# A change to a kernel

A Trainium2 kernel in raw Bass for eight cores. Each change is traced through the code before it is run; then its result is given, and at the end why.

## The inputs

From the reference program:

~~~python
D_MODEL = 1024
BATCH = 32
SEQ = 2048
DEPTH = 1
MIX_WIDTH = D_MODEL
POOL_WIDTH = MIX_WIDTH // 2
POOL_WINDOWS = (2, 4, 8, 16)
POOL_GROUPS = len(POOL_WINDOWS)
POOL_CH = POOL_WIDTH // POOL_GROUPS
SGU_WIDTH = MIX_WIDTH - POOL_WIDTH
SGU_HEADS = 4
SGU_HD = SGU_WIDTH // SGU_HEADS
CHUNK = 128
IN_COLS = POOL_WIDTH + 2 * SGU_WIDTH
D_FF = int(math.ceil((8 * D_MODEL / 3) / 256) * 256)
LN_EPS = 1e-5
DEEPNORM_ALPHA = float((2.0 * DEPTH) ** 0.25)
DEEPNORM_BETA = float((8.0 * DEPTH) ** -0.25)
kernel_name = "hybrid_pool_sgu_deepnorm_layer"
def setup_inputs(seed: int = 0) -> dict:
    key = jax.random.key(seed)
    ks = jax.random.split(key, 16)
    f32 = jnp.float32
    def nrm(k, shape, scale):
        return jax.random.normal(k, shape, f32) * scale
    return {
        "x": jax.random.normal(ks[0], (BATCH, SEQ, D_MODEL), f32),
        "w_in": nrm(ks[1], (DEPTH, D_MODEL, IN_COLS), D_MODEL ** -0.5),
        "pool_w": nrm(ks[2], (DEPTH, POOL_GROUPS, POOL_CH, POOL_CH), POOL_CH ** -0.5),
        "pool_scale": 1.0 + nrm(ks[3], (DEPTH, POOL_WIDTH), 0.1),
        "sgu_ln_g": 1.0 + nrm(ks[4], (DEPTH, SGU_WIDTH), 0.01),
        "sgu_ln_b": nrm(ks[5], (DEPTH, SGU_WIDTH), 0.01),
        "sgu_w": nrm(ks[6], (DEPTH, SGU_HEADS, CHUNK, CHUNK), CHUNK ** -0.5),
        "sgu_b": 1.0 + nrm(ks[7], (DEPTH, SGU_HEADS, CHUNK), 0.01),
        "w_out": nrm(ks[8], (DEPTH, MIX_WIDTH, D_MODEL), MIX_WIDTH ** -0.5 * DEEPNORM_BETA),
        "ln1_g": 1.0 + nrm(ks[9], (DEPTH, D_MODEL), 0.01),
        "ln1_b": nrm(ks[10], (DEPTH, D_MODEL), 0.01),
        "w_gate_up": nrm(ks[11], (DEPTH, D_MODEL, 2 * D_FF), D_MODEL ** -0.5),
        "w_down": nrm(ks[12], (DEPTH, D_FF, D_MODEL), D_FF ** -0.5 * DEEPNORM_BETA),
        "ln2_g": 1.0 + nrm(ks[13], (DEPTH, D_MODEL), 0.01),
        "ln2_b": nrm(ks[14], (DEPTH, D_MODEL), 0.01),
    }
~~~

## The kernel

This version passes the check below. Parts that the changes do not touch are left out, as marked.

~~~python
import numpy as np
from contextlib import ExitStack
import concourse.bass as bass
import concourse.mybir as mybir
from concourse.bass_utils import run_bass_kernel_spmd
F32 = mybir.dt.float32
F16 = mybir.dt.float16
AF = mybir.ActivationFunctionType
ALU = mybir.AluOpType
N_CORES = 8
D = 1024
SEQ = 2048
TOK = 4 * SEQ
T = 1024
NT = TOK // T
LAST = NT - 1
DFF = 2816
NJ = DFF // 128
NH = NJ // 2
ALPHA = float(2.0 ** 0.25)
# ... lines 21 to 25 left out
    def up(self, event):
        self.value += self.step
        self.when[event] = self.value
        return self.sem, self.step
    def at(self, event):
        return self.sem, self.when.get(event, 1)
class Banks:
    def __init__(self, full, free):
        self.full, self.free, self.bank = full, free, {}
    def room(self, b):
        return self.free[b].sem, self.full[b].value
    def fill(self, b, event):
        self.bank[event] = b
        return self.full[b].up(event)
    def filled(self, event):
        return self.full[self.bank.get(event, 0)].at(event)
    def empty(self, event):
        return self.free[self.bank.get(event, 0)].sem, 1
    def emptied(self, event):
        b = self.bank.get(event, 0)
        return self.free[b].sem, self.full[b].at(event)[1]
class Waits:
    def __init__(self, engine):
        self.engine, self.passed = engine, {}
    def wait_ge(self, sem, value):
        if value > self.passed.get(id(sem), 0):
            self.passed[id(sem)] = value
            self.engine.wait_ge(sem, value)
class Rehearsal:
    def then_inc(self, sem, step):
        return self
    def wait_ge(self, sem, value):
        return self
# ... lines 59 to 61 left out
    tensor_tensor_scan = tensor_copy = memset = bn_stats = bn_aggr = dma_start = same
# ... lines 63 to 68 stand in the diff
PLAIN = tuple((dh, k0, min(k0 + 2, NH)) for dh in range(2) for k0 in range(0, NH, 2))
KPARTS = ((0, 4), (4, 8), (8, 11))
TR_ORDER = (0, 4, 1, 5, 2, 6, 3, 7)
HEAD = ((1, 0), (2, 0), (1, 1), (2, 1), (6, 0), (6, 1), (5, 0), (7, 0), (1, 2), (3, 0), (4, 0), (2, 2),
        (5, 1), (7, 1), (6, 2), (3, 1), (4, 1))
HB = {"B11": 0, "B21": 1, "B22": 2, "T1": 3, "T2": 4, "T3": 5, "T4": 6}
A_HALF = NJ * 1024
A11, A12, A21, A22, E1 = 0, NH * 1024, A_HALF, A_HALF + NH * 1024, 12288
# ... lines 77 to 88 stand in the diff
            if 0 <= c - dj < NJ:
                yield name, c - dj
def build_nc():
    nc = bass.Bass("TRN2", target_bir_lowering=False)
    def din(name, shape):
        return nc.dram_tensor(name, list(shape), F32, kind="ExternalInput").ap()
    x_d = din("x", [TOK, D])
# ... lines 96 to 116 left out
    out_d = nc.dram_tensor("out", [TOK, D], F32, kind="ExternalOutput").ap()
# ... lines 118 to 121 left out
    with ExitStack() as es:
        def sb(name, shape, dt):
            return es.enter_context(nc.sbuf_tensor("sb_" + name, list(shape), dt))
        aR = sb("a", [128, 2 * NJ * 512], F16)
        hT = sb("hT", [128, 7 * 2048], F16)
        H = sb("h", [128, 12, D], F32)
        M = sb("mix", [128, 8, T], F16)
        XS = sb("xs", [128, 8192], F16)
        ring = sb("ring", [128, 7 * 2048], F16)
# ... lines 131 to 137 left out
        g1T = sb("g1T", [128, 8], F32)
        b1T = sb("b1T", [128, 8], F32)
# ... lines 140 to 145 left out
        st = sb("st", [128, 24, 8], F32)
        stv = sb("stv", [128, 8, 12], F32)
        junk = sb("junk", [128, D], F16)
        ps = es.enter_context(nc.psum_tensor("ps", [128, 8, 512], F32))
# ... lines 150 to 153 left out
        def landed(name):
            return signal(name, 16)
        banks = Banks([signal(f"bank{b}_full") for b in range(8)], [signal(f"bank{b}_free") for b in range(8)])
        plain_used = signal("plain_weights_used")
        ring_in = [landed(f"ring{s}_loaded") for s in range(7)]
        ring_cast = [landed(f"ring{s}_cast") for s in range(7)]
        gu_cast = [[landed(f"gu{s}_cast{p}") for p in range(2)] for s in range(4)]
# ... lines 161 to 168 stand in the diff
        in_out = [landed(f"win{c}_stored") for c in range(6)]
        wout_out = [landed(f"wout{q}_stored") for q in range(4)]
        prep_in = [landed(f"prep{i}_loaded") for i in range(2)]
# ... lines 172 to 174 left out
        a_gu = signal("act_gate_up")
# ... lines 176 to 181 left out
        v_gu = signal("dve_gate_up")
        v_sgu = signal("dve_gated")
        v_asum = signal("dve_hidden_sums")
# ... lines 185 to 191 left out
        def fv(region, byte_lo, n):
            return region[:, byte_lo // 2: byte_lo // 2 + 2 * n].bitcast(F32)
        def hv(region, byte_lo, n):
            return region[:, byte_lo // 2: byte_lo // 2 + n]
# ... lines 196 to 199 left out
        z16 = [hv(aR, i * 2048, D) for i in range(4)] + [hv(hT, 24576, D), hv(hT, 26624, D), hv(aR, A_HALF, D),
                                                        hv(aR, A_HALF + 2048, D)]
        Xh = [XS[:, h * 4096:(h + 1) * 4096].rearrange("p (k t) -> p k t", k=8) for h in range(2)]
        foldW = hv(hT, 20480, 4096).rearrange("p (d g c) -> p d g c", d=2, g=4)
# ... lines 204 to 209 stand in the diff
            return ring[:, s * 3584 + i * 512: s * 3584 + (i + n) * 512]
        def hTv(n, k0=0, k1=4):
            return hT[:, HB[n] * 2048 + k0 * 512: HB[n] * 2048 + k1 * 512]
# ... lines 213 to 219 left out
        def tensor(e):
            w = Waits(e)
            turn = [0]
            def next_bank():
                turn[0] += 1
                return (turn[0] - 1) % 8
# ... lines 226 to 239 left out
            def channels(mt, kind, c, half):
# ... lines 241 to 244 left out
                w.wait_ge(*x_in[half * 2 + 1].at(mt))
                wv = rw(IN_SLOT[chunk]).rearrange("p (k c) -> p k c", k=8)
                for k in range(8):
# ... lines 248 to 256 stand in the diff
                pv = ps[:, bank, :].bitcast(F16)
                for q in range(4):
                    ins = e.transpose(pv[:, q * 128:(q + 1) * 128], z16[half * 4 + q][:, k * 128:(k + 1) * 128], ident[:])
                ins.then_inc(*banks.fill(bank, ("tr", mt, half, k)))
# ... lines 261 to 278 left out
            def input_stage(mt, prev):
# ... lines 280 to 289 left out
                done = 0
                for n in range(16):
                    channels(mt, "xp" if n < 8 else "u", n % 8 // 2, n % 2)
                    if mt == 0 and n == 11:
                        setup()
# ... lines 295 to 301 stand in the diff
                w.wait_ge(*v_set.at("wsT"))
                w.wait_ge(*banks.room(bank))
                for q in range(4):
                    ins = e.matmul(ps[:, bank, q * 128:(q + 1) * 128], lhsT=zv[:, half * 4 + q, h * 128:(h + 1) * 128],
                                   rhs=wsT[:, h, :], start=True, stop=True, skip_group_check=True)
                ins.then_inc(*banks.fill(bank, ("sg", mt, h, half)))
            def output_stage(mt):
# ... lines 309 to 315 stand in the diff
                    if mt == 0:
                        for g in range(4):
# ... lines 318 to 335 stand in the diff
                w.wait_ge(*banks.room(bank))
# ... lines 337 to 348 left out
                for k in range(4):
                    ins = e.matmul(ps[:, bank, :], lhsT=wv[:, k, :], rhs=h[:, k, :], start=first and k == 0, stop=k == 3,
                                   skip_group_check=True)
# ... lines 352 to 397 stand in the diff
                        bank = PLAIN_BANKS[b]
                        if k0 == 0:
                            w.wait_ge(*banks.room(bank))
# ... lines 401 to 418 left out
            for mt in range(NT):
                down = plain_down_stage() if mt == 0 else down_stage(mt)
# ... lines 421 to 433 stand in the diff
                w.wait_ge(*banks.filled(("v", mt, b)))
# ... lines 435 to 449 left out
            def transposed(mt, half, n):
                k = TR_ORDER[n]
                key = ("tr", mt, half, k)
                w.wait_ge(*banks.filled(key))
                w.wait_ge(*const_in["g1T"].at(0))
                w.wait_ge(*const_in["b1T"].at(0))
                to = ("B11", "T3")[half] if k < 4 else ("B21", "B22")[half]
                pv = ps[:, banks.bank.get(key, 0), :].bitcast(F16)
                e.activation(out=hTv(to, k % 4, k % 4 + 1), in_=pv[:, 0:512], func=AF.Identity, scale=g1T[:, k:k + 1],
                             bias=b1T[:, k:k + 1]).then_inc(*banks.empty(key))
# ... lines 460 to 466 stand in the diff
                w.wait_ge(*p_rstd.at((1, mt, b // 4)))
# ... lines 468 to 474 stand in the diff
                    for g in range(4):
                        key = ("fold", dh, g)
                        w.wait_ge(*banks.filled(key))
                        e.activation(out=foldW[:, dh, g, :], in_=ps[:, banks.bank.get(key, 0), :],
                                     func=AF.Copy).then_inc(*banks.empty(key))
            def input_stage(mt, prev):
                for b in range(8):
                    v_gelu(mt, b)
                    if prev is not None and 1 <= b <= 4:
                        normalise(prev, b + 3)
                done = 0
                for n in range(16):
                    (xp_copy if n < 8 else u_gelu)(mt, n % 8 // 2, n % 2)
                    if mt == 0 and n == 11:
                        folded()
                    if prev is not None and n >= 3:
                        for _ in range(1 if n < 9 else 2):
                            if done < 16:
                                transposed(prev, done // 8, done % 8)
                                done += 1
            def output_stage(mt):
                for b in range(4):
                    square(1, mt, b, (mt % 2) * 8 + b)
                for b in range(4):
# ... lines 499 to 524 stand in the diff
                            w.wait_ge(*banks.emptied(("gu", mt, j - 2, 7)))
                        e.activation(out=s4, in_=ps[:, bank, :], func=AF.Copy).then_inc(*banks.empty(key))
                    elif name == 3:
                        w.wait_ge(*banks.filled(key))
# ... lines 529 to 534 stand in the diff
            input_stage(0, None)
            output_stage(0)
            input_stage(1, 0)
# ... lines 538 to 553 stand in the diff
                w.wait_ge(*const_in["sguw"].at(0))
                w.wait_ge(*const_in["mask"].at(0))
# ... lines 556 to 577 left out
            def pooled(mt, g):
# ... lines 579 to 591 left out
                if not odd:
                    e.tensor_copy(out=ylast[:, g:g + 1], in_=yv[:, T - 1:T]).then_inc(*v_pool.up(("last", mt, g)))
                    w.wait_ge(*const_in["cw"].at(0))
                    e.tensor_tensor(out=yv[:, 0:16], in0=yv[:, 0:16], in1=cw[:, g, :],
                                    op=ALU.mult).then_inc(*v_pool.up(("start", mt, g)))
# ... lines 597 to 604 stand in the diff
                            w.wait_ge(*banks.emptied(("tr", mt, 1, k)))
                    elif n in ("T2", "T4"):
                        w.wait_ge(*v_tsum.at((mt, "T1" if n == "T2" else "T2", a)))
                    if n == "T4":
                        w.wait_ge(*banks.filled(("tr", mt, 1, 7)))
                    e.tensor_tensor(out=hTv(n, a, a + 2), in0=hTv(x, a, a + 2), in1=hTv(y, a, a + 2),
                                    op=ALU.subtract).then_inc(*v_tsum.up((mt, n, a)))
            def gated(mt, h, half):
# ... lines 613 to 622 left out
                w.wait_ge(*banks.emptied(key))
                w.wait_ge(*banks.emptied(("u", mt, h, half)))
# ... lines 625 to 631 stand in the diff
                                       op1=ALU.add, **accum).then_inc(*banks.empty(key))
            def mean(of, mt, b, row, keys):
                for key in keys:
                    w.wait_ge(*banks.emptied(key))
# ... lines 636 to 642 stand in the diff
                w.wait_ge(*const_in["b1B" if of == 1 else "b2B"].at(0))
# ... lines 644 to 655 stand in the diff
                for b in bs:
                    yield from affine(of, mt, b)
            def input_stage(mt, prev, spare):
# ... lines 659 to 672 left out
                    bias_table()
# ... lines 674 to 681 stand in the diff
                    row = (mt % 2) * 8 + b
                    if dh == 0:
                        w.wait_ge(*rows_in[row_slot(mt, b)].at((mt, b)))
                    residual(mt, b, dh, ("out", mt, b, dh), ALPHA, row)
                    if dh == 1:
                        mean(1, mt, b, row, [("out", mt, b, 0), ("out", mt, b, 1)])
                    next(spare, None)
# ... lines 689 to 703 left out
            def down_sums(k):
# ... lines 705 to 708 left out
                e.tensor_tensor(out=prep(k, 5), in0=prep(k, 2), in1=prep(k, 4), op=ALU.subtract).then_inc(*v_prep.up((k, 5)))
# ... lines 710 to 737 stand in the diff
                        w.wait_ge(*banks.emptied(("gu", mt, j, 7)))
                        e.tensor_tensor(out=a2, in0=a2, in1=l2, op=ALU.mult).then_inc(*v_gu.up(("a2", mt, j)))
# ... lines 740 to 747 left out
                        e.tensor_tensor(out=a1, in0=a1, in1=l1, op=ALU.mult).then_inc(*v_gu.up(("a1", mt, j)))
# ... lines 749 to 764 left out
            def down_stage(mt):
# ... lines 766 to 788 left out
                for i in range(4):
                    w.wait_ge(*banks.emptied(("dn", mt, 4, i)))
# ... lines 791 to 803 stand in the diff
                for dh in range(2):
# ... lines 805 to 817 left out
            input_stage(1, 0, nothing)
            for mt in range(NT):
# ... lines 820 to 832 stand in the diff
                    for _ in chain(late, affines(2, mt, range(4))):
                        pass
        def gpsimd(e):
            w = Waits(e)
            def rstd(of, mt, b0):
# ... lines 838 to 882 left out
            def load_gate_up(j):
# ... lines 884 to 891 left out
                e.dma_start(out=blk(s, 0, 2), in_=w_gu_d[j, :, 0:1024]).then_inc(*gu_cast[s][0].up((0, j)))
# ... lines 893 to 901 stand in the diff
                    w.wait_ge(*banks.filled(("dn", 0, PLAIN[g - 7][0], 7)))
# ... lines 903 to 947 left out
            for mt in range(NT):
# ... lines 949 to 957 left out
                elif mt + 2 < NT:
                    w.wait_ge(*v_gu.at(("a1", mt, NJ - 1)))
                    w.wait_ge(*banks.filled(("dn", mt, PHASES[2], 0)))
                    load_x(mt + 2, 0)
# ... lines 962 to 969 stand in the diff
# ... lines 970 to 973 left out
        def sync(e):
# ... lines 975 to 977 left out
            def load_row(mt, b):
                s = row_slot(mt, b)
                if mt == 0:
                    w.wait_ge(*banks.filled(("xp", 0, b // 2, b % 2)))
                elif mt == 1 and b < 4:
                    w.wait_ge(*banks.filled(("out", 0, 7, 1)))
                    w.wait_ge(*wout_out[1].at(0))
                    w.wait_ge(*wout_out[3].at(0))
# ... lines 986 to 1000 stand in the diff
            def load_in(mt, c):
# ... lines 1002 to 1007 left out
                else:
                    w.wait_ge(*banks.filled(("out", mt - 1, 7, 1 if c == 3 else 0)))
# ... lines 1010 to 1037 stand in the diff
                e.dma_start(out=rw(s, 0, (k1 - k0) * 512),
                            in_=scr_dn[DN_BLOCK[PHASES[at]], :, k0 * 512:k1 * 512]).then_inc(*ring_in[s].up(("dn", mt, i)))
            def gate_up_room(mt, j):
                if j >= 4:
                    w.wait_ge(*banks.filled(("gu", mt, j - 4, 4)))
                elif mt < LAST:
# ... lines 1044 to 1053 stand in the diff
                        w.wait_ge(*gu_out[s][2].at((1, j - 4)))
# ... lines 1055 to 1106 left out
            for mt in range(NT):
# ... lines 1108 to 1127 left out
                elif 1 < mt < LAST:
                    for b in range(4):
# ... lines 1130 to 1141 stand in the diff
                        load_in(mt + 2, 0)
# ... lines 1143 to 1150 stand in the diff
                            load_in(mt + 2, c)
# ... lines 1152 to 1163 left out
        for engine in (tensor, scalar, vector, gpsimd, sync):
# ... lines 1165 to 1242 left out
~~~

## The check

Each version is built for the chip and then run in the instruction-level simulator with its race detector on. The run must end, and the outputs must be finite and agree with the reference within bounds. A version can fail by a data race, a semaphore race, a deadlock, NaN or inf, wrong values, a read of memory that it has not written, or a refusal by the build. The simulator fills memory that was never written with NaN and refuses most reads of bytes that still belong to an earlier tile.

## Change 1, to the kernel above

~~~diff
--- before.py
+++ after.py
@@ -63,6 +63,7 @@
 IN_SLOT = {0: 1, 1: 2, 4: 3, 5: 4, 2: 5, 3: 6}
 OUT_SLOT = (4, 5, 6, 0)
 PHASES = (0, 1, 4, 5, 3, 6, 2)
+ROWS_LAST = (3, 0, 1, 2)
 DN_BLOCK = {0: 0, 1: 1, 2: 2, 5: 3, 3: 4, 4: 5, 6: 6}
 XB, YB = (5, 6, 7, 4), (0, 1, 2, 3)
 PLAIN_BANKS = (5, 6, 7, 4, 0, 1, 2, 3)
@@ -77,12 +78,26 @@
 XP_O, XP_W, Y_O = 12288, 1280, 8192
 U_O, Z_O = A_HALF + 14336, A_HALF + 6144
 S1O, S2O, S4O, SL1O, SL2O = 0, 4096, 8192, 12288, 14336
-def dn_slot(i):
-    return (4 + i) % 7
+def plain_slot(g):
+    return (4 + g) % 7
+def dn_slot(mt, i):
+    if mt == LAST - 1:
+        return i % 3 + (0 if i // 3 % 2 else 4)
+    return (i if mt == LAST else 4 + i) % 7
+def out_slot(mt, q):
+    return 3 + q if mt == LAST else OUT_SLOT[q]
+def dn_before(mt, i):
+    return max([p for p in range(i) if dn_slot(mt, p) == dn_slot(mt, i)], default=None)
 def row_slot(mt, b):
-    return b if b >= 4 or mt % 2 == 0 else 8 + b
-def gu_order():
-    for name, j in HEAD:
+    if b >= 4:
+        return b + 8 if mt == LAST else b
+    return b if mt % 2 == 0 else 8 + b
+def gu_slot(mt, j):
+    return (j + (2 if mt == LAST else 0)) % 4
+def ring_columns(mt, s):
+    return [j for j in range(NJ - 4, NJ) if gu_slot(mt, j) * 3584 < (s + 1) * 2048 and (gu_slot(mt, j) + 1) * 3584 > s * 2048]
+def gu_order(done=0):
+    for name, j in HEAD[done:]:
         yield name, j
     for c in range(3, NJ + 1):
         for name, dj in ((1, 0), (5, 1), (2, 0), (7, 1), (6, 0), (3, 1), (4, 1)):
@@ -161,8 +176,8 @@
         gu_in = [[landed(f"gu{s}_loaded{p}") for p in range(2)] for s in range(4)]
         gu_out = [[landed(f"gu{s}_stored{p}") for p in range(4)] for s in range(4)]
         x_in = [landed(f"x{i}_loaded") for i in range(4)]
-        rows_in = [landed(f"row{s}_loaded") for s in range(12)]
-        rows_out = [landed(f"row{s}_stored") for s in range(12)]
+        rows_in = [landed(f"row{s}_loaded") for s in range(16)]
+        rows_out = [landed(f"row{s}_stored") for s in range(16)]
         const_in = {n: landed("const_" + n) for n in (
             "ident", "sgT", "scaleT", "cw", "g1T", "b1T", "sguw", "mask", "sb", "bs", "poolw", "outp", "outs",
             "g1B", "b1B", "g2B", "b2B")}
@@ -204,6 +219,13 @@
         wsg = H[:, 8:10, :].rearrange("p a c -> p (a c)").bitcast(F16).rearrange("p (d h c) -> p d h c", d=2, h=4)
         woutp = H[:, 10:12, :].rearrange("p a c -> p (a c)").bitcast(F16)
         poolw16 = hv(hT, 9216, 512)
+        Mflat = M[:].rearrange("p k t -> p (k t)")
+        Xrows = XS[:].bitcast(F32).rearrange("p (b c) -> p b c", b=4)
+        def hrow(mt, b):
+            s = row_slot(mt, b)
+            return H[:, s, :] if s < 12 else Xrows[:, s - 12, :]
+        def scratch(mt):
+            return Mflat if mt == LAST else XS
         def rw(s, lo=0, hi=2048):
             return ring[:, s * 2048 + lo: s * 2048 + hi]
         def blk(s, i, n=1):
@@ -248,9 +270,8 @@
                     ins = e.matmul(ps[:, bank, :], lhsT=wv[:, k, (c % 2) * 128:(c % 2) * 128 + 128], rhs=Xh[half][:, k, :],
                                    start=k == 0, stop=k == 7, skip_group_check=True)
                 ins.then_inc(*banks.fill(bank, (kind, mt, c, half)))
-            def transposes(mt, half, n):
+            def transposes(mt, half, n, bank):
                 k = TR_ORDER[n]
-                bank = next_bank()
                 w.wait_ge(*banks.room(bank))
                 w.wait_ge(*const_in["ident"].at(0))
                 w.wait_ge(*a_z.at((mt, half * 4 + 3)))
@@ -295,7 +316,7 @@
                     if prev is not None and n >= 3:
                         for _ in range(1 if n < 9 else 2):
                             if done < 16:
-                                transposes(prev, done // 8, done % 8)
+                                transposes(prev, done // 8, done % 8, next_bank())
                                 done += 1
             def gate(mt, half, h, bank):
                 w.wait_ge(*v_z.at((mt, half * 4 + 3)))
@@ -309,7 +330,7 @@
                 turn[0] = 0
                 for n in range(16):
                     dh, b = n // 4 % 2, n // 8 * 4 + n % 4
-                    bank = next_bank()
+                    bank = YB[n % 4] if mt == LAST else next_bank()
                     w.wait_ge(*banks.room(bank))
                     w.wait_ge(*v_sgu.at((mt, 3, b // 4)))
                     w.wait_ge(*v_pool.at((mt, 3)))
@@ -318,18 +339,18 @@
                             w.wait_ge(*banks.emptied(("fold", dh, g)))
                         w.wait_ge(*const_in["outs"].at(0))
                     else:
-                        w.wait_ge(*ring_in[OUT_SLOT[dh * 2]].at(("out", mt, dh * 2)))
-                        w.wait_ge(*ring_in[OUT_SLOT[dh * 2 + 1]].at(("out", mt, dh * 2 + 1)))
+                        w.wait_ge(*ring_in[out_slot(mt, dh * 2)].at(("out", mt, dh * 2)))
+                        w.wait_ge(*ring_in[out_slot(mt, dh * 2 + 1)].at(("out", mt, dh * 2 + 1)))
                     for k in range(8):
                         if mt == 0:
                             wk = foldW[:, dh, k, :] if k < 4 else wsg[:, dh, k - 4, :]
                         else:
-                            wk = rw(OUT_SLOT[dh * 2 + k // 4], (k % 4) * 512, (k % 4) * 512 + 512)
+                            wk = rw(out_slot(mt, dh * 2 + k // 4), (k % 4) * 512, (k % 4) * 512 + 512)
                         ins = e.matmul(ps[:, bank, :], lhsT=M[:, k, b * 128:(b + 1) * 128], rhs=wk, start=k == 0,
                                        stop=k == 7, skip_group_check=True)
                     ins.then_inc(*banks.fill(bank, ("out", mt, b, dh)))
             def product(mt, name, j):
-                s = j % 4
+                s = gu_slot(mt, j)
                 i, of, bank, first = {1: (0, "B11", j % 3, True), 2: (1, "B21", 4, True), 6: (2, "T2", j % 3, False),
                                       5: (3, "T1", j % 3, False), 7: (4, "T3", 3, True), 3: (6, "B22", j % 3, False),
                                       4: (5, "T4", 3, False)}[name]
@@ -352,46 +373,62 @@
                 ins.then_inc(*banks.fill(bank, ("gu", mt, j, name)))
             def gate_up_stage(mt, down):
                 gated = 0
-                for name, j in gu_order():
+                for name, j in gu_order(4 if mt == LAST else 0):
                     product(mt, name, j)
                     if name in (2, 3) and mt < LAST and gated < 8 and j + (name == 3) >= 3:
                         gate(mt + 1, gated // 4, gated % 4, 5 + gated % 3)
                         gated += 1
                     if j + (name not in (1, 2, 6)) == NJ:
                         next(down)
-            def down_phase(mt, at):
+            def down_chain(mt, at, i, k0, k1):
                 prod = PHASES[at]
                 of = {0: (aR, A11), 1: (aR, A12), 4: (aR, A11), 5: (aR, A21), 3: (hT, E1), 6: (aR, A22), 2: (aR, A12)}[prod]
-                fill = XB if at % 2 == 0 else YB
+                bank = (XB if at % 2 == 0 else YB)[i]
                 first = at in (0, 1, 3)
-                for k0, k1 in KPARTS if at == 0 else ((0, NH),):
-                    for i in range(4):
-                        bank = fill[i]
-                        if k0 == 0:
-                            w.wait_ge(*banks.room(bank))
-                        if at == 0:
-                            w.wait_ge(*v_gu.at(("a1", mt, k1 - 1)))
-                        elif at == 1:
-                            w.wait_ge(*v_gu.at(("a1", mt, NJ - 1)))
-                        elif at == 5:
-                            w.wait_ge(*v_gu.at(("a2", mt, NJ - 1)))
-                        else:
-                            w.wait_ge(*v_asum.at((mt, prod)))
-                        for k in range(k0, k1):
-                            if k % 4 == 0:
-                                w.wait_ge(*ring_in[dn_slot(at * 3 + k // 4)].at(("dn", mt, at * 3 + k // 4)))
-                            ins = e.matmul(ps[:, bank, :], lhsT=hv(of[0], of[1] + k * 1024 + i * 256, 128),
-                                           rhs=rw(dn_slot(at * 3 + k // 4), (k % 4) * 512, (k % 4 + 1) * 512),
-                                           start=first and k == 0, stop=k == NH - 1, skip_group_check=True)
-                        if k1 == NH:
-                            ins.then_inc(*banks.fill(bank, ("dn", mt, prod, i)))
-                        yield
+                if k0 == 0:
+                    w.wait_ge(*banks.room(bank))
+                if at == 0:
+                    w.wait_ge(*v_gu.at(("a1", mt, k1 - 1)))
+                elif at == 1:
+                    w.wait_ge(*v_gu.at(("a1", mt, NJ - 1)))
+                elif at == 5:
+                    w.wait_ge(*v_gu.at(("a2", mt, NJ - 1)))
+                else:
+                    w.wait_ge(*v_asum.at((mt, prod)))
+                for k in range(k0, k1):
+                    s = dn_slot(mt, at * 3 + k // 4)
+                    if k % 4 == 0:
+                        w.wait_ge(*ring_in[s].at(("dn", mt, at * 3 + k // 4)))
+                    ins = e.matmul(ps[:, bank, :], lhsT=hv(of[0], of[1] + k * 1024 + i * 256, 128),
+                                   rhs=rw(s, (k % 4) * 512, (k % 4 + 1) * 512),
+                                   start=first and k == 0, stop=k == NH - 1, skip_group_check=True)
+                if k1 == NH:
+                    ins.then_inc(*banks.fill(bank, ("dn", mt, prod, i)))
             def down_stage(mt):
-                for at in range(7):
-                    yield from down_phase(mt, at)
+                for at in range(6 if mt == LAST - 1 else 7):
+                    for k0, k1 in KPARTS if at == 0 else ((0, NH),):
+                        for i in range(4):
+                            down_chain(mt, at, i, k0, k1)
+                            yield
+            def last_boundary():
+                output_stage(LAST)
+                for i in ROWS_LAST:
+                    down_chain(LAST - 1, 6, i, 0, NH)
+                    if i == 3:
+                        for n in range(8):
+                            transposes(LAST, 0, n, YB[n % 4])
+                    elif i < 2:
+                        if i == 1:
+                            for n in range(4):
+                                transposes(LAST, 1, n, (2, 3, 5, 6)[n])
+                        product(LAST, 1, i)
+                        product(LAST, 2, i)
+                        if i == 1:
+                            for n in range(4, 8):
+                                transposes(LAST, 1, n, (2, 3, 5, 6)[n - 4])
             def plain_down_stage():
                 for g, (dh, k0, k1) in enumerate(PLAIN):
-                    s = dn_slot(g)
+                    s = plain_slot(g)
                     n = k1 - k0
                     rv = rw(s, 0, n * 1024).rearrange("p (k b c) -> p k b c", k=n, b=2)
                     for b in range(8):
@@ -421,13 +458,11 @@
                 gate_up_stage(mt, down)
                 for _ in down:
                     pass
-                if mt < LAST:
+                if mt + 2 < NT:
                     output_stage(mt + 1)
-                    if mt + 2 < NT:
-                        input_stage(mt + 2, mt + 1)
-                    else:
-                        for n in range(16):
-                            transposes(mt + 1, n // 8, n % 8)
+                    input_stage(mt + 2, mt + 1)
+                elif mt < LAST:
+                    last_boundary()
         def scalar(e):
             w = Waits(e)
             def v_gelu(mt, b):
@@ -460,7 +495,7 @@
             def square(of, mt, b, row):
                 w.wait_ge(*v_mean.at((of, mt, b)))
                 w.wait_ge(a_sq.sem, a_sq.value)
-                e.activation(out=junk[:], in_=H[:, row_slot(mt, b), :], func=AF.Square, bias=st[:, row, 2:3],
+                e.activation(out=junk[:], in_=hrow(mt, b), func=AF.Square, bias=st[:, row, 2:3],
                              accum_out=st[:, row, 3:4]).then_inc(*a_sq.up((of, mt, b)))
             def normalise(mt, b):
                 row = (mt % 2) * 8 + b
@@ -468,7 +503,7 @@
                 if mt == 0:
                     for q in range(4):
                         w.wait_ge(*wout_out[q].at(0))
-                e.activation(out=z16[b], in_=H[:, row_slot(mt, b), :], func=AF.Identity, scale=st[:, row, 5:6],
+                e.activation(out=z16[b], in_=hrow(mt, b), func=AF.Identity, scale=st[:, row, 5:6],
                              bias=st[:, row, 6:7]).then_inc(*a_z.up((mt, b)))
             def folded():
                 for dh in range(2):
@@ -499,26 +534,31 @@
                     normalise(mt, b)
                 for b in range(4, 8):
                     square(1, mt, b, (mt % 2) * 8 + b)
+            def gate_copy(mt, j):
+                key = ("gu", mt, j, 1)
+                w.wait_ge(*banks.filled(key))
+                if j >= 2:
+                    w.wait_ge(*a_gu.at(("l1", mt, j - 2)))
+                e.activation(out=fv(scratch(mt), S1O + j % 2 * 2048, 512), in_=ps[:, j % 3, :],
+                             func=AF.Copy).then_inc(*banks.empty(key))
             def gate_up_stage(mt):
-                for name, j in gu_order():
+                for name, j in gu_order(4 if mt == LAST else 0):
                     q = j % 2
                     bank = j % 3
-                    s1, s2, s4 = fv(XS, S1O + q * 2048, 512), fv(XS, S2O + q * 2048, 512), fv(XS, S4O + q * 2048, 512)
-                    l1, l2 = hv(XS, SL1O + q * 1024, 512), hv(XS, SL2O + q * 1024, 512)
+                    s1, s2, s4 = fv(scratch(mt), S1O + q * 2048, 512), fv(scratch(mt), S2O + q * 2048, 512), fv(scratch(mt), S4O + q * 2048, 512)
+                    l1, l2 = hv(scratch(mt), SL1O + q * 1024, 512), hv(scratch(mt), SL2O + q * 1024, 512)
                     key = ("gu", mt, j, name)
                     if name == 1:
-                        w.wait_ge(*banks.filled(key))
-                        e.activation(out=s1, in_=ps[:, bank, :], func=AF.Copy).then_inc(*banks.empty(key))
-                    elif name == 2:
-                        w.wait_ge(*banks.emptied(key))
-                        if j >= 2:
-                            w.wait_ge(*v_gu.at(("a1", mt, j - 2)))
-                        e.activation(out=l1, in_=s1, func=AF.Silu).then_inc(*a_gu.up(("l1", mt, j)))
+                        gate_copy(mt, j)
                     elif name == 6:
                         w.wait_ge(*banks.filled(key))
                         if j >= 2:
                             w.wait_ge(*banks.emptied(("gu", mt, j - 2, 4)))
                         e.activation(out=s2, in_=ps[:, bank, :], func=AF.Copy).then_inc(*banks.empty(key))
+                        w.wait_ge(*banks.emptied(("gu", mt, j, 2)))
+                        if j >= 2:
+                            w.wait_ge(*v_gu.at(("a1", mt, j - 2)))
+                        e.activation(out=l1, in_=s1, func=AF.Silu).then_inc(*a_gu.up(("l1", mt, j)))
                     elif name == 5:
                         w.wait_ge(*banks.filled(key))
                         if j >= 2:
@@ -529,6 +569,18 @@
                         if j >= 2:
                             w.wait_ge(*v_gu.at(("a2", mt, j - 2)))
                         e.activation(out=l2, in_=ps[:, bank, :], func=AF.Silu).then_inc(*banks.empty(key))
+                        if mt == LAST and 1 <= j <= 4:
+                            squares2(LAST - 1, (j - 1,))
+            def last_boundary():
+                output_stage(LAST)
+                for b in range(4, 8):
+                    normalise(LAST, b)
+                gate_copy(LAST, 0)
+                transposed(LAST, 1, 0)
+                transposed(LAST, 1, 2)
+                gate_copy(LAST, 1)
+                transposed(LAST, 1, 4)
+                transposed(LAST, 1, 6)
             def squares2(mt, bs):
                 for b in bs:
                     square(2, mt, b, 16 + b)
@@ -538,16 +590,13 @@
             for mt in range(NT):
                 gate_up_stage(mt)
                 squares2(mt, range(4, 8))
-                squares2(mt, range(4))
-                if mt < LAST:
+                if mt == LAST - 1:
+                    last_boundary()
+                else:
+                    squares2(mt, range(4))
+                if mt + 2 < NT:
                     output_stage(mt + 1)
-                    if mt + 2 < NT:
-                        input_stage(mt + 2, mt + 1)
-                    else:
-                        for b in range(4, 8):
-                            normalise(mt + 1, b)
-                        for n in range(16):
-                            transposed(mt + 1, n // 8, n % 8)
+                    input_stage(mt + 2, mt + 1)
         def vector(e):
             w = Waits(e)
             def setup():
@@ -597,8 +646,19 @@
                     w.wait_ge(*v_pool.at(("start", mt, g)))
                 e.scalar_tensor_tensor(out=M[:, g, :], in0=xp[:, g, 16:1040], scalar=-float(width), in1=yv, op0=ALU.mult,
                                        op1=ALU.add).then_inc(*v_pool.up((mt, g)))
-            def token_sums(mt, a):
-                for n, x, y in (("T1", "T3", "B11"), ("T2", "B22", "T1"), ("T3", "B22", "T3"), ("T4", "B21", "T2")):
+            def transposed(mt, half, n):
+                k = TR_ORDER[n]
+                key = ("tr", mt, half, k)
+                w.wait_ge(*banks.filled(key))
+                w.wait_ge(*const_in["g1T"].at(0))
+                w.wait_ge(*const_in["b1T"].at(0))
+                to = ("B11", "T3")[half] if k < 4 else ("B21", "B22")[half]
+                pv = ps[:, banks.bank.get(key, 0), :].bitcast(F16)
+                e.tensor_scalar(out=hTv(to, k % 4, k % 4 + 1), in0=pv[:, 0:512], scalar1=g1T[:, k:k + 1],
+                                scalar2=b1T[:, k:k + 1], op0=ALU.mult, op1=ALU.add).then_inc(*banks.empty(key))
+            def token_sums(mt):
+                for n, x, y, a in (("T1", "T3", "B11", 0), ("T2", "B22", "T1", 0), ("T1", "T3", "B11", 2), ("T2", "B22", "T1", 2),
+                                   ("T3", "B22", "T3", 0), ("T3", "B22", "T3", 2), ("T4", "B21", "T2", 0), ("T4", "B21", "T2", 2)):
                     if n == "T1":
                         for k in (a, a + 1, a + 4, a + 5):
                             w.wait_ge(*banks.emptied(("tr", mt, 0, k)))
@@ -625,7 +685,7 @@
                 e.tensor_tensor(out=mv, in0=mv, in1=uv[:, h, half * 512:half * 512 + 512],
                                 op=ALU.mult).then_inc(*v_sgu.up((mt, h, half)))
             def residual(mt, b, dh, key, scale, total_row):
-                hh = H[:, row_slot(mt, b), dh * 512:(dh + 1) * 512]
+                hh = hrow(mt, b)[:, dh * 512:(dh + 1) * 512]
                 accum = {} if total_row is None else {"accum_out": st[:, total_row, dh:dh + 1]}
                 w.wait_ge(*banks.filled(key))
                 e.scalar_tensor_tensor(out=hh, in0=hh, scalar=scale, in1=ps[:, banks.bank.get(key, 0), :], op0=ALU.mult,
@@ -636,7 +696,7 @@
                 e.tensor_scalar(out=st[:, row, 2:3], in0=st[:, row, 0:1], scalar1=st[:, row, 1:2], scalar2=-1.0 / D,
                                 op0=ALU.add, op1=ALU.mult).then_inc(*v_mean.up((of, mt, b)))
             def affine(of, mt, b):
-                s = row_slot(mt, b)
+                hh = hrow(mt, b)
                 row = 16 + b if of == 2 else (mt % 2) * 8 + b
                 gB, bB = (g1B, b1B) if of == 1 else (g2B, b2B)
                 w.wait_ge(*const_in["g1B" if of == 1 else "g2B"].at(0))
@@ -644,12 +704,12 @@
                 w.wait_ge(*a_sq.at((of, mt, b)))
                 if of == 1:
                     w.wait_ge(*a_z.at((mt, b)))
-                e.scalar_tensor_tensor(out=H[:, s, :], in0=H[:, s, :], scalar=st[:, row, 2:3], in1=gB[:], op0=ALU.add,
+                e.scalar_tensor_tensor(out=hh, in0=hh, scalar=st[:, row, 2:3], in1=gB[:], op0=ALU.add,
                                        op1=ALU.mult).then_inc(*v_aff.up(("half", of, mt, b)))
                 yield
                 w.wait_ge(*p_rstd.at((of, mt, b // 4)))
                 w.wait_ge(*v_aff.at(("half", of, mt, b)))
-                e.scalar_tensor_tensor(out=H[:, s, :], in0=H[:, s, :], scalar=st[:, row, 5:6], in1=bB[:], op0=ALU.mult,
+                e.scalar_tensor_tensor(out=hh, in0=hh, scalar=st[:, row, 5:6], in1=bB[:], op0=ALU.mult,
                                        op1=ALU.add).then_inc(*v_aff.up((of, mt, b)))
                 yield
             def affines(of, mt, bs):
@@ -674,8 +734,7 @@
                 for _ in spare:
                     pass
                 if prev is not None:
-                    token_sums(prev, 0)
-                    token_sums(prev, 2)
+                    token_sums(prev)
             def output_stage(mt, spare):
                 for n in range(16):
                     dh, b = n // 4 % 2, n // 8 * 4 + n % 4
@@ -710,28 +769,32 @@
                 e.tensor_tensor(out=prep(k, 3), in0=prep(k, 2), in1=prep(k, 3), op=ALU.subtract).then_inc(*v_prep.up((k, 3)))
                 w.wait_ge(*v_prep.at((k, 5)))
                 e.tensor_tensor(out=prep(k, 6), in0=prep(k, 1), in1=prep(k, 5), op=ALU.subtract).then_inc(*v_prep.up((k, 6)))
+            def gate_sum(mt, j):
+                key = ("gu", mt, j, 2)
+                s1 = fv(scratch(mt), S1O + j % 2 * 2048, 512)
+                w.wait_ge(*banks.filled(key))
+                w.wait_ge(*banks.emptied(("gu", mt, j, 1)))
+                e.tensor_tensor(out=s1, in0=ps[:, 4, :], in1=s1, op=ALU.add).then_inc(*banks.empty(key))
             def gate_up_stage(mt, spare):
                 if mt <= 1:
                     weight_sums(mt, 0)
                     weight_sums(mt, 1)
                 gates = 0
-                for name, j in gu_order():
+                for name, j in gu_order(4 if mt == LAST else 0):
                     q = j % 2
-                    s1, s2, s4 = fv(XS, S1O + q * 2048, 512), fv(XS, S2O + q * 2048, 512), fv(XS, S4O + q * 2048, 512)
-                    l1, l2 = hv(XS, SL1O + q * 1024, 512), hv(XS, SL2O + q * 1024, 512)
+                    s1, s2, s4 = fv(scratch(mt), S1O + q * 2048, 512), fv(scratch(mt), S2O + q * 2048, 512), fv(scratch(mt), S4O + q * 2048, 512)
+                    l1, l2 = hv(scratch(mt), SL1O + q * 1024, 512), hv(scratch(mt), SL2O + q * 1024, 512)
                     a1, a2 = av(0, j), av(1, j)
                     key = ("gu", mt, j, name)
                     if name == 2:
-                        w.wait_ge(*banks.filled(key))
-                        w.wait_ge(*banks.emptied(("gu", mt, j, 1)))
-                        e.tensor_tensor(out=s1, in0=ps[:, 4, :], in1=s1, op=ALU.add).then_inc(*banks.empty(key))
+                        gate_sum(mt, j)
                     elif name == 7:
                         w.wait_ge(*banks.filled(key))
                         w.wait_ge(*banks.emptied(("gu", mt, j, 5)))
                         e.tensor_tensor(out=a2, in0=ps[:, 3, :], in1=s4, op=ALU.add).then_inc(*banks.empty(key))
                         if mt <= 1 and j + 2 < NJ:
                             weight_sums(mt, j + 2)
-                        elif mt > 1 and (j < 2 or j >= 6):
+                        elif mt > 1 and (j >= 6 or mt < LAST and j < 2):
                             next(spare, None)
                     elif name == 3:
                         w.wait_ge(*banks.emptied(key))
@@ -791,13 +854,34 @@
                     residual(mt, 4 + i, 0, ("dn", mt, 6, i), 1.0, 20 + i)
                     mean(2, mt, 4 + i, 20 + i, [("dn", mt, 3, i), ("dn", mt, 6, i)])
                 late = affines(2, mt, range(4, 8))
-                for i in range(4):
-                    residual(mt, i, 1, ("dn", mt, 2, i), ALPHA, 16 + i)
-                    mean(2, mt, i, 16 + i, [("dn", mt, 1, i), ("dn", mt, 2, i)])
-                    if i > 0:
-                        next(late)
-                        next(late)
+                if mt != LAST - 1:
+                    for i in range(4):
+                        last_residual(mt, i)
+                        if i > 0:
+                            next(late)
+                            next(late)
                 return late
+            def last_residual(mt, i):
+                residual(mt, i, 1, ("dn", mt, 2, i), ALPHA, 16 + i)
+                mean(2, mt, i, 16 + i, [("dn", mt, 1, i), ("dn", mt, 2, i)])
+            def last_boundary(late):
+                output_stage(LAST, late)
+                for i in ROWS_LAST:
+                    if i == 1:
+                        last_residual(LAST - 1, i)
+                        transposed(LAST, 1, 1)
+                        transposed(LAST, 1, 3)
+                        gate_sum(LAST, i)
+                        transposed(LAST, 1, 5)
+                        transposed(LAST, 1, 7)
+                        token_sums(LAST)
+                    else:
+                        last_residual(LAST - 1, i)
+                        if i == 3:
+                            for n in range(8):
+                                transposed(LAST, 0, n)
+                        elif i == 0:
+                            gate_sum(LAST, i)
             def plain_down_stage():
                 for b in range(8):
                     w.wait_ge(*v_aff.at((1, 0, b)))
@@ -820,13 +904,13 @@
                 early = affines(2, mt - 1, range(4)) if mt > 1 else nothing
                 gate_up_stage(mt, chain(early, affines(1, mt, range(8))))
                 late = plain_down_stage() if mt == 0 else down_stage(mt)
-                if mt < LAST:
+                if mt == LAST - 1:
+                    last_boundary(late)
+                    for _ in late:
+                        pass
+                elif mt < LAST:
                     output_stage(mt + 1, late)
-                    if mt + 2 < NT:
-                        input_stage(mt + 2, mt + 1, late)
-                    else:
-                        token_sums(mt + 1, 0)
-                        token_sums(mt + 1, 2)
+                    input_stage(mt + 2, mt + 1, late)
                     for _ in late:
                         pass
                 else:
@@ -893,9 +977,9 @@
                 e.dma_start(out=blk(s, 5, 2), in_=w_gu_d[j, :, 1024:2048]).then_inc(*gu_cast[s][1].up((0, j)))
             def load_plain(g):
                 dh, k0, k1 = PLAIN[g]
-                s = dn_slot(g)
+                s = plain_slot(g)
                 if g < 7:
-                    for j in ((18,), (18, 19), (19,), (20,), (20, 21), (21,), (18, 21))[g]:
+                    for j in ring_columns(0, s):
                         w.wait_ge(*banks.filled(("gu", 0, j, 4)))
                         w.wait_ge(*gu_out[j % 4][0].at((0, j)))
                 elif PLAIN[g - 7][2] == NH:
@@ -962,8 +1046,11 @@
                     w.wait_ge(*banks.filled(("dn", mt, PHASES[4], 0)))
                     load_x(mt + 2, 1)
                 rstd(2, mt, 4)
+                if mt == LAST - 1:
+                    rstd(1, LAST, 0)
+                    rstd(1, LAST, 4)
                 rstd(2, mt, 0)
-                if mt < LAST:
+                if mt + 2 < NT:
                     rstd(1, mt + 1, 0)
                     rstd(1, mt + 1, 4)
                     if mt + 2 < NT:
@@ -986,15 +1073,18 @@
                 elif mt == 2 and b < 4:
                     w.wait_ge(*prep_out[0].at(10))
                     w.wait_ge(*prep_out[1].at(9))
+                elif mt == LAST and b >= 4:
+                    w.wait_ge(*v_gu.at(("a1", LAST - 1, NJ - 1)))
+                    w.wait_ge(*v_gu.at(("a2", LAST - 1, NJ - 1)))
                 else:
                     w.wait_ge(*rows_out[s].at((mt - (1 if b >= 4 else 2), b)))
                 r0 = mt * T + b * 128
-                e.dma_start(out=H[:, s, :], in_=x_d[r0:r0 + 128, :]).then_inc(*rows_in[s].up((mt, b)))
+                e.dma_start(out=hrow(mt, b), in_=x_d[r0:r0 + 128, :]).then_inc(*rows_in[s].up((mt, b)))
             def store_row(mt, b):
                 s = row_slot(mt, b)
                 r0 = mt * T + b * 128
                 w.wait_ge(*v_aff.at((2, mt, b)))
-                e.dma_start(out=out_d[r0:r0 + 128, :], in_=H[:, s, :]).then_inc(*rows_out[s].up((mt, b)))
+                e.dma_start(out=out_d[r0:r0 + 128, :], in_=hrow(mt, b)).then_inc(*rows_out[s].up((mt, b)))
             def store_in(c):
                 w.wait_ge(*ring_cast[IN_SLOT[c]].at(("in", 0, c)))
                 e.dma_start(out=scr_in[c], in_=rw(IN_SLOT[c])).then_inc(*in_out[c].up(0))
@@ -1010,28 +1100,29 @@
                 w.wait_ge(*in_out[c].at(0))
                 e.dma_start(out=rw(s), in_=scr_in[c]).then_inc(*ring_in[s].up(("in", mt, c)))
             def load_out(mt, q):
-                s = OUT_SLOT[q]
+                s = out_slot(mt, q)
                 if mt == 1:
                     if q == 3:
                         w.wait_ge(*plain_used.at(10))
                     else:
                         w.wait_ge(*plain_used.at(7 + q))
                 else:
-                    w.wait_ge(*banks.filled(("dn", mt - 1, PHASES[4 if q == 0 else 5], 3)))
+                    w.wait_ge(*banks.filled(("dn", mt - 1, PHASES[4 if q == 0 or mt == LAST else 5], 3)))
                 w.wait_ge(*wout_out[q].at(0))
                 e.dma_start(out=rw(s), in_=scr_out[q]).then_inc(*ring_in[s].up(("out", mt, q)))
             def load_down(mt, i):
-                s = dn_slot(i)
+                s = dn_slot(mt, i)
                 at, part = i // 3, i % 3
                 k0, k1 = KPARTS[part]
-                if i < 7:
-                    for j in ((18,), (18, 19), (19,), (20,), (20, 21), (21,), (18, 21))[i]:
+                before = dn_before(mt, i)
+                if before is None:
+                    for j in ring_columns(mt, s):
                         w.wait_ge(*banks.filled(("gu", mt, j, 4)))
                         if mt == 1:
                             w.wait_ge(*gu_out[j % 4][2].at((1, j)))
                             w.wait_ge(*gu_out[j % 4][3].at((1, j)))
                 else:
-                    w.wait_ge(*banks.filled(("dn", mt, PHASES[(i - 7) // 3], 3)))
+                    w.wait_ge(*banks.filled(("dn", mt, PHASES[before // 3], 3)))
                 if mt == 1:
                     for k in range(k0, k1):
                         w.wait_ge(*prep_out[k % 2].at(k))
@@ -1044,10 +1135,9 @@
                     w.wait_ge(*banks.filled((("v", mt + 1, 7), ("xp", mt + 1, 1, 1), ("u", mt + 1, 1, 1),
                                              ("u", mt + 1, 3, 1))[j]))
                 else:
-                    w.wait_ge(*banks.filled((("out", mt, 7, 1), ("dn", mt - 1, PHASES[6], 3), ("out", mt, 7, 0),
-                                             ("out", mt, 7, 1))[j]))
+                    w.wait_ge(*banks.filled(("out", mt, 7, 1) if j < 2 else ("dn", mt - 1, PHASES[6], ROWS_LAST[3])))
             def load_gate_up(mt, j):
-                s = j % 4
+                s = gu_slot(mt, j)
                 gate_up_room(mt, j)
                 if mt == 1:
                     if j >= 4:
@@ -1130,12 +1220,18 @@
                         load_row(mt + 1, b)
                 if mt > 0:
                     for i in range(2 if mt == 1 else 0, 21):
+                        if mt == LAST - 1 and i == 18:
+                            for q in range(4):
+                                load_out(LAST, q)
                         load_down(mt, i)
                         if mt == 1 and 9 <= i < 13:
                             load_row(2, i - 9)
+                        if mt == LAST - 1 and 9 <= i < 13:
+                            load_row(LAST, i - 5)
                 if mt < LAST:
-                    for q in range(4):
-                        load_out(mt + 1, q)
+                    if mt + 1 < LAST:
+                        for q in range(4):
+                            load_out(mt + 1, q)
                     store_row(mt, 4)
                     store_row(mt, 5)
                     if mt + 2 < NT:
@@ -1143,8 +1239,9 @@
                         load_in(mt + 2, 1)
                     store_row(mt, 6)
                     store_row(mt, 7)
-                    for b in range(4, 8):
-                        load_row(mt + 1, b)
+                    if mt + 1 < LAST:
+                        for b in range(4, 8):
+                            load_row(mt + 1, b)
                     if mt + 2 < NT:
                         load_in(mt + 2, 4)
                         for c in (5, 2, 3):
~~~

### Trace

1. The diff, in order.
 - Constants: `ROWS_LAST`, `plain_slot`, `dn_slot(mt, i)`, `out_slot`, `dn_before`, `row_slot` up to 15, `gu_slot`, `ring_columns`, `gu_order(done)`.
 - Semaphores: `rows_in` and `rows_out` grow to 16.
 - Views: `Mflat`, `Xrows`, `hrow`, `scratch`.
 - Tensor: `transposes` takes a bank; the output stage uses `YB` at LAST and reads `out_slot`; `down_chain` is split out; phase 6 of tile LAST-1 moves into `last_boundary`.
 - Scalar: `gate_copy`, the Silu moved from name 2 to name 6, `last_boundary`, later `squares2`.
 - Vector: its own `transposed`, a new `token_sums` order, `gate_sum`, `last_residual`, `last_boundary`.
 - GpSimd: `ring_columns` waits, `rstd` order.
 - Sync: rows into `XS`, waits of `load_out` and `load_down`, `gate_up_room`, the load order at LAST-1.

2. Numbers. TOK = 8192 and T = 1024, so NT = 8 and LAST = 7. NJ = 22, NH = 11. The ring has 7 slots of 2048 columns, equal to four gate-up blocks of 3584 columns.

3. Does `ring_columns` reproduce the old table? `plain_slot(0)` = 4 covers 8192..10240, inside block 2 (7168..10752), so j = 18. Slot 5 covers 10240..12288, blocks 2 and 3, so 18 and 19. Slot 0 gives 20. Slot 1 covers 2048..4096, blocks 0 and 1, so 20 and 21. Slot 3 covers 6144..8192, blocks 1 and 2, so 21 and 18. All agree with `((18,), (18, 19), (19,), (20,), (20, 21), (21,), (18, 21))`.

4. Can the moved Silu deadlock or lose s1? `gate_copy` for j ≥ 2 waits on `("l1", mt, j - 2)`. In HEAD, (6,0) comes before (1,2), and in the steady loop (1,3) follows (6,1), which HEAD holds. The Silu waits `banks.emptied(("gu", mt, j, 2))`, raised by `gate_sum`, whose inputs are the name 1 and name 2 products, issued before name 6. The l1 overwrite keeps its a1 wait. No cycle appears in the printed lines; the a1 branch itself is left out.

5. Does the new `token_sums` order overwrite T3 early? Both T1 halves read T3 first, then T3 is written for a = 0 and a = 2, and T4 comes last. T1 and T2 precede their readers, and T2 and T4 keep their `v_tsum` waits. Both bank halves are emptied before use. This closes in order, on the printed part.

6. Rows 12 to 15 lie in `XS`: `Xrows` is 8192 fp16 read as 4 rows of 1024 fp32, an exact fit. `load_row(7, 4..7)` waits on the last a1 and a2 of tile 6, which come after the readers of s1, s2, l1 and l2. For tile 7 the scratch moves to `Mflat`. Its first write is `gate_copy(7, 0)`, on a product issued behind `output_stage(7)` and the row-3 down chain; TensorE matmuls start and complete in program order, so the M reads are over.

7. Gate-up of tile 7: `gu_slot(7, 0)` = 2 covers columns 7168..10752, ring slots 3 to 5, and j = 1 covers slots 5 and 6. Both wait `("out", 7, 7, 1)`, the last output chain. j = 2 and 3 occupy slots 0 to 2 and wait the phase-6 chain of `ROWS_LAST[3]` = 2, the last issued. Closed.

8. Down slots of tile 6: `i % 3 + (0 if i // 3 % 2 else 4)`. This conditional gives 0 when `i // 3` is odd. So i = 0..2 (phase 0) take 4, 5, 6; phase 1 takes 0, 1, 2; phase 2 takes 4, 5, 6; phase 3 takes 0, 1, 2; phase 4 (i = 12..14) takes 4, 5, 6; phase 5 (i = 15..17) takes 0, 1, 2; phase 6 (i = 18..20) takes 4, 5, 6. Phase 6 therefore shares slots 4 to 6 with phase 4.

9. Out slots: `out_slot(7, q)` = 3, 4, 5, 6. Does the load wait for the slots' former readers? It waits `("dn", 6, PHASES[4], 3)`, the last chain of phase 4, the last reader of slots 4 to 6 up to then. That side closes.

10. Who writes slots 4 to 6 next? The sync loop at i == 18 runs `for q in range(4): load_out(LAST, q)` and then `load_down(mt, i)`. `dn_before(6, 18)` takes the largest p < 18 with slot 4, which is 12, and `before // 3` = 4, so `load_down(6, 18)` waits `("dn", 6, PHASES[4], 3)`. That is the event `load_out` has already passed, so the wait adds nothing. `load_down` writes all 2048 columns of slot 4 (KPARTS (0, 4)), where `load_out(7, 1)` has just been sent. Slots 5 and 6 meet the same, for q = 2 and 3 against i = 19 and 20; i = 20 writes only 1536 columns.

11. Does any line order the two writers, or the output matmuls before `load_down`? `output_stage(LAST)` on the tensor engine reads `rw(out_slot(...))` after phase 5 and before `down_chain(6, 6, ...)`. `load_down` has no wait on `("out", 7, ...)` nor on `ring_in[4]`. The Trainium skill's DMA page says two DMAs through the same queue are not ordered, and only the full completion semaphore gives order. So two DMAs write slot 4 with nothing between them, and `load_down` also overwrites weights that the output matmuls read.

12. Step 7 needs a correction. Gate-up j = 0 and 1 of tile 7 fill slots 3 to 6 after `("out", 7, 7, 1)`, while phase 6 still reads slots 4 to 6 in `last_boundary`. That is a second unordered pair, later in time.

13. Semaphore side: both DMAs of step 10 also raise `ring_in[4]` by 16 while in flight together, so the wait for `("out", 7, 1)` can be met partly by increments of the down load. This comes from the same place, and the overlapping writes to the same bytes accompany it.

14. Deadlock question: every wait in the sync sequence at i = 18..20 names phase 4, done before the output stage, so the queue advances and the run reaches the overlap. Nothing in the printed lines points to a build refusal.

15. Weighing. The collision in slots 4 to 6 happens on every schedule, since both loads share one satisfied wait. Wrong values and the shared semaphore follow from the same collision. The forecast is a data race in SBUF, first between `load_out(7, 1)` and `load_down(6, 18)` in ring slot 4, with a semaphore report as the lesser possibility.

Verdict before the run: it fails with a data race (chance of passing: 3 in 100).

### Result

The version failed with a data race.

~~~text
RaceCondition: Single-core race (core 0)
WRITE(sb_ring) without proper synchronization with prior op WRITE(sb_ring) that updates ring4_loaded to 496, but this WRITE only waited on ring4_loaded >= 480. Both are SDMA packets (numbered per (queue, engine) ring, over the whole run, in the order their producers registered them): prior is packets on HWDGE queue of SP (qSPDynamicHW) engines 0,1,2,3,4,5,6,7,8,9,10,11,12,13,14,15 (#682 on engine 0); current is packets on HWDGE queue of SP (qSPDynamicHW) engines 0,1,2,3,4,5,6,7,8,9,10,11,12,13,14,15 (#685 on engine 0): same ring (engine 0), but no packet from #682 up to (not including) #685 ca [cut]
Prior Instruction I-24887 :  SP DMACopy out=[dt.float16@sb_ring_set+8192:[[14336, 128], [1, 2048]]] in=[dt.float16@scr_out_set+262144:[[2048, 128], [1, 2048]]] queue=qSPDynamicHW mode=Copy oob_is_err=True cce_op=AluOpType.bypass single_packet=False ant_dge_precooked=True  update:S[ring4_loaded]+=16
Current Instruction I-24890 :  SP DMACopy out=[dt.float16@sb_ring_set+8192:[[14336, 128], [1, 2048]]] in=[dt.float16@scr_dn_set+1441792:[[5632, 128], [1, 2048]]] queue=qSPDynamicHW mode=Copy oob_is_err=True cce_op=AluOpType.bypass single_packet=False ant_dge_precooked=True  update:S[ring4_loaded]+=16
~~~

## Trying a fix

Steps 10 and 11 found it: I-24887 is `load_out(7, 1)` and I-24890 `load_down(6, 18)`, both into ring slot 4, raising `ring4_loaded`. The fault is `dn_slot` giving phase 6 slots 4 to 6; `gate_up_room` already treats slots 0 to 2 as phase 6's, which also cures step 12.

~~~diff
--- before.py
+++ after.py
@@ -83,5 +83,5 @@
 def dn_slot(mt, i):
     if mt == LAST - 1:
-        return i % 3 + (0 if i // 3 % 2 else 4)
+        return i % 3 + (0 if i // 3 % 2 or i >= 18 else 4)
     return (i if mt == LAST else 4 + i) % 7
 def out_slot(mt, q):
~~~

Phase 6 of tile 6 now takes slots 0, 1, 2, and `dn_before(6, 18)` becomes 15, so its loads wait for the last chain of phase 5, which is issued before the output stage: no cycle. Output weights alone hold 3 to 6. Gate-up blocks 0 and 1 of tile 7 follow phase 6; blocks 2 and 3 follow the outputs. The remaining risk is a second fault in the reordered boundary, partly resting on unprinted lines. Chance of passing: 87 in 100.

The patched version passed the check.

The run confirms that giving phase 6 slots 0 to 2 removes the race, and that the reordered boundary passes in the simulator; the patched version was not run on a chip. The patch cures the fault by separating the two users. It gives up the overlap of the phase 6 loads with phase 5, since they now wait for its last chain.

## Why change 1 failed

The rule is in the Trainium skill's DMA page: the writes of two DMAs on one queue are not ordered, so the second needs a wait that covers the first's completion, and here also the readers of its data. Before the change, phase 6 sat in slots 1, 2, 3 and the output weights in 4, 5, 6, 0, so the two never shared a slot. A chip would be harmed: `output_stage(LAST)` can read down weights instead (not run).

The trace in hindsight. The forecast was right; steps 8 to 11 decided it.

Step 7, "j = 2 and 3 occupy slots 0 to 2", is false: block 1 is columns 3584..7168 and slot 3 starts at 6144, so they reach slot 3. Step 7's "Closed" for j = 0 and 1 is false too, as step 12 itself shows.

Step 14, "every wait in the sync sequence at i = 18..20 names phase 4", is false: `load_out` also waits `wout_out[q].at(0)`.

The second pair of step 12 was not reported; the patched version lacks it, since phase 6 leaves slots 4 to 6. The shared `ring_in[4]` of step 13 goes with it. Step 4 rests partly on the left-out a1 branch.

To carry over. When a change moves a load earlier on a queue and remaps ring slots, list the slot of every load still to come and check that its wait covers the last reader and writer of that slot, including the load just moved.
